# A change to a kernel

A Trainium2 kernel in raw Bass. Each change is traced through the code before it is run; then its result is given, and at the end why.

## The inputs

From the reference program:

~~~python
D_MODEL = 1024
BATCH = 1
SEQ = 256
DEPTH = 2
GRID_W = 64
CTX_LEN = 256
HEAD_DIM = 64
ROPE_PAIRS_PER_AXIS = HEAD_DIM // 4
ROPE_THETA = 10000.0
EPS = 1e-6
Q_BLOCK = 128
NA_HEADS = 8
WIN_ROWS = 8
WIN_COLS = 16
GQA_HEADS = 8
GQA_KV_HEADS = 2
NA_W = NA_HEADS * HEAD_DIM
GQA_Q_W = GQA_HEADS * HEAD_DIM
GQA_KV_W = GQA_KV_HEADS * HEAD_DIM
AB_SPLITS = [NA_W, 2 * NA_W, 3 * NA_W, 3 * NA_W + GQA_Q_W, 3 * NA_W + GQA_Q_W + GQA_KV_W]
AB_IN = 3 * NA_W + GQA_Q_W + 2 * GQA_KV_W
AB_OUT = NA_W + GQA_Q_W
DIFF_HEADS = D_MODEL // (2 * HEAD_DIM)
DIFF_W = DIFF_HEADS * 2 * HEAD_DIM
DIFF_IN = 3 * DIFF_W
N_EXPERTS = 64
TOP_K = 8
D_EXPERT = D_MODEL // 4
ROUTED_SCALE = 2.5
MOE_BLOCK = 128
N_EVEN = (DEPTH + 1) // 2
N_ODD = DEPTH // 2
kernel_name = 'hybrid_na_gqa_diffattn_moe_dit'
_drawn_inputs = setup_inputs
def setup_inputs(seed: int = 0) -> dict:
    key = jax.random.key(seed)
    keys = jax.random.split(key, 29)
    D, E, F = D_MODEL, N_EXPERTS, D_EXPERT
    def normal(i, shape, scale):
        return jax.random.normal(keys[i], shape, jnp.float32) * scale
    def gain(i, shape):
        return 1.0 + normal(i, shape, 0.05)
    return {
        'x': normal(0, (BATCH, SEQ, D), 1.0),
        'c': normal(1, (BATCH, D), 1.0),
        'ctx': normal(2, (BATCH, CTX_LEN, D), 1.0),
        'c_ctx': normal(3, (D,), 1.0),
        'ada_w': normal(4, (DEPTH, D, 6 * D), 0.5 * D ** -0.5),
        'ada_b': normal(5, (DEPTH, 6 * D), 0.02),
        'norm_mix': gain(6, (DEPTH, D)),
        'norm_ffn': gain(7, (DEPTH, D)),
        'ab_w_in': normal(8, (N_EVEN, D, AB_IN), D ** -0.5),
        'ab_w_out': normal(9, (N_EVEN, AB_OUT, D), AB_OUT ** -0.5),
        'na_rpb': normal(10, (N_EVEN, NA_HEADS, 2 * WIN_ROWS - 1, 2 * WIN_COLS - 1), 0.05),
        'gqa_q_gain': gain(11, (N_EVEN, HEAD_DIM)),
        'gqa_k_gain': gain(12, (N_EVEN, HEAD_DIM)),
        'diff_w_in': normal(13, (N_ODD, D, DIFF_IN), D ** -0.5),
        'diff_w_out': normal(14, (N_ODD, DIFF_W, D), DIFF_W ** -0.5),
        'diff_lq1': normal(15, (N_ODD, HEAD_DIM), 0.1),
        'diff_lk1': normal(16, (N_ODD, HEAD_DIM), 0.1),
        'diff_lq2': normal(17, (N_ODD, HEAD_DIM), 0.1),
        'diff_lk2': normal(18, (N_ODD, HEAD_DIM), 0.1),
        'diff_sub_gain': gain(19, (N_ODD, 2 * HEAD_DIM)),
        'router_w': normal(20, (DEPTH, D, E), D ** -0.5),
        'router_bias': normal(21, (DEPTH, E), 0.01),
        'expert_w_gate': normal(22, (DEPTH, E, D, F), D ** -0.5),
        'expert_w_up': normal(23, (DEPTH, E, D, F), D ** -0.5),
        'expert_w_down': normal(24, (DEPTH, E, F, D), F ** -0.5),
        'shared_w_gate': normal(25, (DEPTH, D, F), D ** -0.5),
        'shared_w_up': normal(26, (DEPTH, D, F), D ** -0.5),
        'shared_w_down': normal(27, (DEPTH, F, D), F ** -0.5),
        'final_norm': gain(28, (D,)),
    }
def setup_inputs(seed=0):
    import zlib
    import numpy as np
    out = dict(_drawn_inputs(seed))
    spreads = {}
    factors = {'na_rpb': 8.0,
     'gqa_q_gain': 5.254,
     'gqa_k_gain': 6.732,
     'diff_lk1': 2.781,
     'diff_lk2': 3.674,
     'diff_sub_gain': 3.006}
    for name, (base, spread) in spreads.items():
        noise = np.random.default_rng([zlib.crc32(name.encode()), seed]).standard_normal(out[name].shape)
        drawn = base * np.exp(spread * noise) if base else spread * noise
        out[name] = jnp.asarray(drawn.astype(out[name].dtype))
    for name, factor in factors.items():
        out[name] = (out[name] * factor).astype(out[name].dtype)
    return out
~~~

## The kernel

This version passes the check below. Parts that the changes do not touch are left out, as marked.

~~~python
from contextlib import ExitStack
import numpy as np
import concourse.bass as bass
from concourse import mybir
F32 = mybir.dt.float32
BF16 = mybir.dt.bfloat16
I32 = mybir.dt.int32
ALU = mybir.AluOpType
ACT = mybir.ActivationFunctionType
AX = mybir.AxisListType.X
P = 128
D = 1024
KD = D // P
CTX = 256
LAT = 256
GRID_W = 64
WIN_COLS = 16
WIN_ROWS = 8
HEAD = 64
NA_HEADS = 8
GQA_HEADS = 8
GQA_KV = 2
HEADS = NA_HEADS + GQA_HEADS
DIFF_HEADS = 8
EPS = 1e-6
SCALE = HEAD ** -0.5
E = 64
# ... lines 28 to 31 left out
LAM_INIT = 0.8 - 0.6 * float(np.exp(-0.3))
STREAMS = 2
TILES = (CTX + LAT) // P
# ... lines 35 to 37 left out
NA_ROWS = LAT // GRID_W
REL = NA_ROWS + 2
# ... lines 40 to 42 left out
for _name, _n in (("ident", P), ("flip", P), ("before", P), ("ones", P), ("iota", 512), ("pick", 2),
# ... lines 44 to 56 left out
class Plan:
# ... lines 58 to 61 left out
        assert sorted(set(rank for rank, _ in units)) == list(range(E)) and len(units) == sum(caps)
# ... lines 63 to 67 left out
        for u, (rank, _) in enumerate(self.units):
# ... lines 69 to 80 left out
        for rank, _ in self.units[n * UNITS:(n + 1) * UNITS]:
# ... lines 82 to 93 left out
    def table(self):
        t = {"unit": [rank for rank, _ in self.units] + list(range(E)),
             "base": [1 + UNIT * b for _, b in self.units],
# ... lines 97 to 114 left out
def plan_of_512():
# ... lines 116 to 119 left out
    pairs = [(twos.pop(0), twos.pop(0)) for _ in range(9)]
    middle = later_first(large + [(r,) for r in fours], trios[1:-1], pairs[2:-1])
    groups = pairs[0:2] + trios[0:1] + middle + trios[-1:] + pairs[-1:] + [(twos.pop(0), one)]
    return Plan(caps, WEIGHT_RINGS[0], groups)
def plan_of_256():
# ... lines 125 to 129 left out
    pairs = [(twos.pop(0), twos.pop(0)) for _ in range(2)]
    groups = trios[0:1] + later_first(large, threes, trios[1:-1], pairs) + trios[-1:] + [(twos.pop(0), ones.pop(0))]
# ... lines 132 to 136 left out
def constants():
# ... lines 138 to 142 left out
    flip = np.zeros((P, P))
    for half in range(2):
        for i in range(GRID_W):
            flip[half * GRID_W + i, half * GRID_W + GRID_W - 1 - i] = 1.0
    put("flip", flip)
# ... lines 148 to 159 left out
    t = np.arange(LAT)
    pairs = HEAD // 4
    freq = (np.float32(10000.0) ** (-np.arange(pairs, dtype=np.float32) / np.float32(pairs))).astype(np.float32)
# ... lines 163 to 202 left out
class Stream:
    def __init__(self, nc, wb, a):
# ... lines 205 to 208 left out
        for name, src in (("ada_first", ada[0][:, :, 0:2 * D]), ("ab_w_in", a["ab_w_in"][:, :, AB_FIRST * BLOCK:].rearrange("o (k p) n -> p (o k) n", p=P)),
                          ("ab_w_in_rest", a["ab_w_in"][:, :, 0:AB_FIRST * BLOCK].rearrange("o (k p) n -> p (o k) n", p=P)),
                          ("ada_rest", ada[0][:, :, 2 * D:]), ("ada1", ada[1]), ("ab_w_out", a["ab_w_out"].rearrange("o (k p) n -> p (o k) n", p=P)),
# ... lines 212 to 231 left out
class Core:
    def __init__(self, nc, ctx, a):
# ... lines 234 to 239 left out
        self.mod = sb("mod", [P, 2, 6 * KD, STREAMS])
        self.amp = sb("amp", [P, 2, 2, STREAMS, KD])
        self.hT = sb("hT", [P, KD, TILES * P])
        self.silu = sb("silu", [P, KD, 32])
        self.wb = sb("wb", [P, STREAM, KD * BLOCK])
        self.pool = sb("pool", [P, 5, 2 * D])
        self.stream = Stream(nc, self.wb, a)
        self.ps = ctx.enter_context(nc.psum_tensor("ps", [P, 8, 512], F32))
        self.xn = self.piece(0, 2)
    def c(self, name):
        return self.const[:, CONST[name][0]:CONST[name][1]]
    def piece(self, i, n=1):
        flat = self.pool[:, i:i + n].rearrange("p i c -> p (i c)")
        return flat.rearrange("p (t c) -> p t c", c=512 if n == 1 else D)
    def gate_column(self, layer, which, stream, k):
        return self.mod[:, layer, (2 + 3 * which) * KD + k, stream:stream + 1]
    def shift_column(self, layer, which, stream, k):
        return self.mod[:, layer, 3 * which * KD + k, stream:stream + 1]
class Modulation:
    def __init__(self, core, st, jobs, first, sum_banks, col_banks):
        self.core, self.jobs, self.first = core, jobs, first
        self.sum_banks, self.col_banks = sum_banks, col_banks
        self.part = st.sb("part", [P, 2, BLOCK])
        self.sums_ready, self.part_ready = st.sem("sums_ready"), st.sem("part_ready")
        self.colsum_ready, self.col_done = st.sem("colsum_ready"), st.sem("col_done")
    def used(self, n):
        return self.sums_ready, n + 1
    def pe_sums(self, pe, n):
        core, nc = self.core, self.core.nc
# ... lines 269 to 274 stand in the diff
            mm = nc.tensor.matmul(core.ps[g:g + 32, bank, :], core.silu[:, k, :], w[:, k, :], start=k < 4,
                                  stop=k >= 4, skip_group_check=True, tile_position=(0, g))
        mm.then_inc(self.sums_ready, 1)
    def pe_columns(self, pe, n):
        core, nc = self.core, self.core.nc
        pe.wait_ge(self.part_ready, n + 1)
        if n >= len(self.col_banks):
            pe.wait_ge(self.col_done, n - len(self.col_banks) + 1)
        bank = self.col_banks[n % len(self.col_banks)]
        for j in range(4):
            mm = nc.tensor.matmul(core.ps[:, bank, 2 * j:2 * j + 2], self.part[:, n % 2, j * P:(j + 1) * P],
                                  core.c("pick"), start=True, stop=True)
        mm.then_inc(self.colsum_ready, 1)
    def dve_part(self, dve, n):
        dve.wait_ge(self.sums_ready, n + 1)
        if n >= 2:
            dve.wait_ge(self.colsum_ready, n - 1)
        bank = self.sum_banks[n % len(self.sum_banks)]
        self.core.nc.vector.tensor_copy(self.part[:, n % 2, :], self.core.ps[:, bank, :]).then_inc(self.part_ready, 1)
    def dve_take(self, dve, n):
        dve.wait_ge(self.colsum_ready, n + 1)
        layer, block = self.jobs[n]
        out = self.core.mod[:, layer].rearrange("p j s -> p (j s)")[:, 8 * block:8 * block + 8]
        self.core.nc.vector.tensor_copy(out, self.core.ps[:, self.col_banks[n % len(self.col_banks)],
                                                          0:8]).then_inc(self.col_done, 1)
    def dve_finish(self, dve, link):
        core, nc = self.core, self.core.nc
        dve.wait_ge(self.col_done, len(self.jobs))
        per = BLOCK // P
        for layer in sorted({l for l, _ in self.jobs}):
            mine = [b for l, b in self.jobs if l == layer]
            lo, hi = per * min(mine), per * (max(mine) + 1)
            for s in range(STREAMS):
                m = core.mod[:, layer, lo:hi, s]
                link(nc.vector.tensor_tensor(m, m, core.cols[:, 6 * KD * layer + lo:6 * KD * layer + hi], ALU.add))
            for which in range(2):
# ... lines 311 to 314 left out
                for s in range(STREAMS):
# ... lines 316 to 318 left out
class RowNorm:
    def __init__(self, core, st, tiles):
        self.core, self.tiles = core, tiles
# ... lines 322 to 324 left out
    def act_square(self, act, i):
        self.core.nc.scalar.activation(self.core.xn[:, i, :], self.core.x[:, self.tiles[i], :], ACT.Square,
                                       accum_out=self.ss[:, i:i + 1]).then_inc(self.sq_ready, 1)
# ... lines 328 to 343 left out
def modulation(core, a):
    nc = core.nc
    with Stage(nc, "adaln") as st:
        rows = st.sb("rows", [P, P])
        cond = st.sb("cond", [P, STREAMS, KD])
        tmp = st.sb("tmp", [P, 2, STREAMS * KD])
        const_in, rows_in, cond_in = (st.sem(n) for n in ("const_in", "rows_in", "cond_in"))
        x_in = [st.sem(f"x_in{s}") for s in range(STREAMS)]
        norm = RowNorm(core, st, list(range(TILES)))
        e_ready, silu_ready, rowsT, own = (st.sem(n) for n in ("e_ready", "silu_ready", "rowsT", "own"))
        m = Modulation(core, st, [(0, b) for b in range(MOD_FIRST)], 0, [0, 1, 2, 3], [4, 5])
        with nc.Block() as block:
            @block.sync
            def _(sp):
                sp.dma_start(cond[:, 0, :], a["c_ctx"].rearrange("(p k) -> p k", k=KD)).then_inc(cond_in, 16)
                sp.dma_start(cond[:, 1, :], a["c"].rearrange("o (p k) -> (o p) k", k=KD)).then_inc(cond_in, 16)
                core.stream.feed(sp, 2, 0)
                sp.dma_start(core.const[:], a["consts"][:, 0:CONST_W]).then_inc(const_in, 16)
                sp.dma_start(core.x[:, 0:2], a["ctx"].rearrange("o (t p) d -> p (o t) d", p=P)).then_inc(x_in[0], 16)
                core.stream.feed(sp, 3, 0)
# ... lines 364 to 368 left out
                core.stream.feed(sp, MOD_FIRST, 0, m.used)
                core.stream.feed(sp, MOD_FIRST + STREAM, 0, m.used)
            @block.scalar
            def _(act):
                act.wait_ge(cond_in, 32)
                nc.scalar.activation(tmp[:, 0, :], cond[:].rearrange("p s k -> p (s k)"), ACT.Exp,
                                     scale=-1.0).then_inc(e_ready, 1)
# ... lines 376 to 380 left out
            def _(pe):
                pe.wait_ge(silu_ready, 1)
                for n in range(MOD_FIRST):
                    m.pe_sums(pe, n)
                    if n == 0:
                        pe.wait_ge(const_in, 16)
                    if n >= 1:
                        m.pe_columns(pe, n - 1)
                m.pe_columns(pe, MOD_FIRST - 1)
# ... lines 390 to 392 left out
            def _(dve):
                link = Chain(dve, own)
# ... lines 395 to 398 left out
                nc.vector.tensor_tensor(core.silu[:, :, 0:STREAMS].rearrange("p k s -> p s k"), cond[:],
                                        tmp[:, 0, :].rearrange("p (s k) -> p s k", s=STREAMS),
                                        ALU.mult).then_inc(silu_ready, 1)
                for n in range(MOD_FIRST):
                    m.dve_part(dve, n)
                    if n >= 1:
                        m.dve_take(dve, n - 1)
                    for i in ([n] if n < MOD_FIRST - 2 else range(n, TILES) if n == MOD_FIRST - 2 else []):
                        norm.dve_rows(dve, i)
                m.dve_take(dve, MOD_FIRST - 1)
# ... lines 409 to 411 left out
def norm_transpose(core, layer, which, streams, sync=None):
    nc = core.nc
    name = f"norm{layer}{which}"
    with Stage(nc, name) as st:
        xn = core.xn
        turned, taken = st.sem("turned"), [st.sem("taken_dve"), st.sem("taken_act")]
        items = [(i, s, k) for i, s in enumerate(streams) for k in range(KD)]
        def scaled(n):
            i, s, k = items[n]
            return (core.hT[:, k, s * CTX:s * CTX + CTX], core.ps[:, n % 8, 0:CTX],
                    core.amp[:, layer, which, s, k:k + 1], core.shift_column(layer, which, s, k))
        with nc.Block() as block:
# ... lines 424 to 428 left out
            def _(act):
                for n in range(1, len(items), 2):
                    act.wait_ge(turned, n + 1)
                    out, src, amp, shift = scaled(n)
                    nc.scalar.activation(out, src, ACT.Identity, scale=amp, bias=shift).then_inc(taken[1], 1)
# ... lines 434 to 448 left out
def rotate(nc, link, pairs, tmp, cos, sin):
    heads = pairs.shape[1]
    even, odd = pairs[:, :, :, 0], pairs[:, :, :, 1]
# ... lines 452 to 460 left out
class QKNorm:
    ITEMS = [("q", c) for c in range(4)] + [("k", g) for g in range(GQA_KV)]
    def __init__(self, core, st, a, w):
        self.core, self.a, self.w = core, a, w
# ... lines 465 to 470 left out
        self.gains_in, self.own = st.sem("gains_in"), st.sem("own")
# ... lines 472 to 485 left out
    def act_take(self, act):
        for n in range(1, len(self.ITEMS), 2):
            act.wait_ge(self.turned, n + 1)
            self.core.nc.scalar.copy(*self.place(n)).then_inc(self.taken[1], 1)
    def dve_take(self, dve):
        for n in range(0, len(self.ITEMS), 2):
            dve.wait_ge(self.turned, n + 1)
            self.core.nc.vector.tensor_copy(*self.place(n)).then_inc(self.taken[0], 1)
    def dve_norm(self, dve):
        core, nc = self.core, self.core.nc
        gain, sq, ss, sk, tmp, kdup = self.gain, self.sq, self.ss, self.sk, self.tmp, self.kdup
        q, k = self.w.qb, self.w.kvb[:, :, 0:GQA_KV * HEAD]
        link = Chain(dve, self.own)
        nk = GQA_KV * HEAD
        ksq = kdup[:].rearrange("p t g u d -> p t (g u d)")[:, :, 0:nk]
        nc.vector.tensor_tensor(sq[:], q[:], q[:], ALU.mult)
        link(nc.vector.tensor_tensor(ksq, k, k, ALU.mult))
        nc.vector.tensor_reduce(ss[:, 0, :], sq[:].rearrange("p t (h d) -> p (t h) d", d=HEAD), AX, ALU.add)
        link(nc.vector.tensor_reduce(sk[:, 0, :].rearrange("p (t g) -> p t g", t=TILES),
                                     ksq.rearrange("p t (g d) -> p t g d", d=HEAD), AX, ALU.add))
# ... lines 506 to 512 left out
        for t in range(TILES):
            qt = q[:, t, :].rearrange("p (h d) -> p h d", d=HEAD)
            kt = k[:, t, :].rearrange("p (h d) -> p h d", d=HEAD)
            for x, heads, r, g in ((qt, GQA_HEADS, ss, 0), (kt, GQA_KV, sk, 1)):
# ... lines 517 to 524 left out
            ins = nc.vector.tensor_copy(kdup[:, t], kt.rearrange("p g (o d) -> p g o d", o=1)
# ... lines 526 to 538 left out
def project_even(core, a, w):
# ... lines 540 to 542 left out
    first = core.stream.start["ab_w_in"]
    with Stage(nc, "proj0") as st:
        pad = st.sb("rpb_pad", [NA_HEADS * rows, P])
        rpb_sem, rpb_ready = st.pool_sem("rpb_sem"), st.sem("rpb_ready")
        summed, taken = st.sem("summed"), st.sem("taken")
        blocks = [3, 4, 0, 1, 2]
        items = [(b, j) for b in blocks for j in range(4)]
# ... lines 550 to 554 left out
        with nc.Block() as block:
            @block.sync
            def _(sp):
                qk.load(sp)
                core.stream.feed(sp, core.stream.end["ab_w_in_rest"] + STREAM, first, lambda b: (summed, 4 * b + 4))
            @block.gpsimd
            def _(pool):
# ... lines 562 to 568 left out
                for half in range(2):
                    for h in range(NA_HEADS):
                        start = (h * rows + WIN_ROWS - 1 - 2 - half) * P
                        src = bass.AP(w.rpb_rows.tensor, start, [[1, GRID_W], [P, REL], [1, GRID_W]])
                        pool.dma_start(w.bias[half * GRID_W:(half + 1) * GRID_W, h], src).then_inc(rpb_sem, 16)
                pool.wait_ge(rpb_sem, 32 + 16 * 2 * NA_HEADS)
                m = core.c("na_mask").rearrange("p (o c) -> p o c", o=1).to_broadcast([P, NA_HEADS * REL, GRID_W])
                b = w.bias[:].rearrange("p h u c -> p (h u) c")
                nc.gpsimd.tensor_tensor(b, b, m, ALU.add).then_inc(rpb_ready, 1)
            @block.tensor
            def _(pe):
                for n, (b, j) in enumerate(items):
                    wb = core.stream.take(pe, first + blocks.index(b))
                    if n >= 8:
                        pe.wait_ge(taken, n - 7)
                    for k in range(KD):
                        if b < 2:
                            lhs, rhs = wb[:, k, j * P:(j + 1) * P], core.hT[:, k, :]
                        else:
                            lhs, rhs = core.hT[:, k, j * P:(j + 1) * P], wb[:, k, 0:widths[b]]
                        mm = nc.tensor.matmul(core.ps[:, n % 8, 0:widths[b]], lhs, rhs, start=k == 0,
                                              stop=k == KD - 1)
                    mm.then_inc(summed, 1)
                pe.wait_ge(taken, len(items))
                qk.pe_turn(pe)
            @block.vector
            def _(dve):
                dve.wait_ge(taken, 8)
                qk.dve_norm(dve)
                qk.dve_take(dve)
            @block.scalar
            def _(act):
                for n, (b, j) in enumerate(items):
                    if n == 8:
                        qk.act_root(act)
                    act.wait_ge(summed, n + 1)
                    nc.scalar.activation(target(b, j), core.ps[:, n % 8, 0:widths[b]], ACT.Copy,
                                         scale=SCALE if b == 0 else 1.0).then_inc(taken, 1)
                qk.act_take(act)
def attend_even(core, w):
    nc = core.nc
    with Stage(nc, "attn0") as st:
        p = st.sb("p", [P, 4, 512])
        pn = st.sb("pn", [P, 4, 512])
        pT = st.sb("pT", [P, 4, 4, CTX])
        mx = st.sb("mx", [P, 4, 4])
        scored, max_ready, exp_ready, recip_ready = (
            st.sem(n) for n in ("scored", "max_ready", "exp_ready", "recip_ready"))
# ... lines 617 to 626 stand in the diff
            else:
                eng.wait_ge(norm_pool, n - (n + 1) // 3 + 1)
        def keys(s):
            return CTX if s == 0 else CTX + LAT
        def operands(h):
            base = HEAD * (h % 2)
            if h < NA_HEADS:
                return base, w.qaT[:, h // 2], w.kaT[:, h // 2]
            j = h - NA_HEADS
            return base, w.qbT[:, j // 2], w.kbT[:, j // (GQA_HEADS // GQA_KV)]
        def values(h, kt):
            if h < NA_HEADS:
                return w.va[:, kt, h * HEAD:(h + 1) * HEAD]
            g = (h - NA_HEADS) // (GQA_HEADS // GQA_KV)
            return w.kvb[:, kt, (GQA_KV + g) * HEAD:(GQA_KV + g + 1) * HEAD]
        with nc.Block() as block:
            @block.sync
            def _(sp):
# ... lines 645 to 704 stand in the diff
                def recip(n):
                    dve.wait_ge(exp_ready, n + 1)
# ... lines 707 to 739 stand in the diff
                    if n >= 4:
# ... lines 741 to 758 stand in the diff
                    nk = keys(items[n][1])
                    pool.wait_ge(recip_ready, n + 1)
                    if n >= 4:
                        pool.wait_ge(turned, n - 3)
                    nc.gpsimd.tensor_scalar(pn[:, n % 4, 0:nk], p[:, n % 4, 0:nk], mx[:, n % 4, 3:4], None,
                                            ALU.mult).then_inc(norm_pool, 1)
def project_out(core, layer, which_w, tiles, oT_at, ffn_gate):
    nc = core.nc
    streams = sorted({t // 2 for t in tiles})
    with Stage(nc, f"out{layer}") as st:
        diag = st.sb("diag", [P, len(streams), KD, P])
        grow = st.sb("grow", [P, len(streams), D])
        prod = st.sb("prod", [P, 2, 512])
        diag_ready, spread, gates_ready = st.sem("diag_ready"), st.sem("spread"), st.sem("gates_ready")
        summed, added, own = st.sem("summed"), st.sem("added"), st.sem("own")
        ffn_diag, ffn_spread, ffn_taken = st.sem("ffn_diag"), st.sem("ffn_spread"), st.sem("ffn_taken")
        ffn_bank = lambda i: 6 if i == 0 else 2
        first = core.stream.start[which_w]
        items = [(t, half) for t in tiles for half in range(2)]
        norm = RowNorm(core, st, tiles)
        with nc.Block() as block:
            @block.tensor
            def _(pe):
                def spread_gates(i):
                    pe.wait_ge(diag_ready, i + 1)
# ... lines 784 to 790 left out
                for n, (t, half) in enumerate(items):
                    wo = core.stream.take(pe, first + half)
                    if n >= 6:
                        pe.wait_ge(added, n - 5)
                    for k in range(KD):
                        mm = nc.tensor.matmul(core.ps[:, n % 6, :], core.hT[:, k, oT_at(t)], wo[:, k, :],
                                              start=k == 0, stop=k == KD - 1)
                    mm.then_inc(summed, 1)
# ... lines 799 to 809 left out
            def _(dve):
# ... lines 811 to 819 left out
                for n, (t, half) in enumerate(items):
# ... lines 821 to 826 left out
                    dve.wait_ge(summed, n + 1)
                    dve.wait_ge(gates_ready, len(streams))
                    cols = slice(half * 512, (half + 1) * 512)
                    nc.vector.tensor_tensor(prod[:, n % 2, :], core.ps[:, n % 6, :],
                                            grow[:, streams.index(t // 2), cols], ALU.mult).then_inc(own, 1)
                    dve.wait_ge(own, n + 1)
# ... lines 833 to 838 left out
            def _(act):
# ... lines 840 to 843 left out
                for i in range(len(streams)):
                    act.wait_ge(ffn_spread, i + 1)
                    bank = ffn_bank(i)
                    nc.scalar.copy(ffn_gate[:, i, :].rearrange("p (h c) -> p h c", h=2),
                                   core.ps[:, bank:bank + 2, :]).then_inc(ffn_taken, 1)
class EvenBuffers:
    def __init__(self, core, stack):
# ... lines 851 to 856 left out
        self.bias = sb("na_bias", [P, NA_HEADS, REL, GRID_W])
        self.rpb_rows = nc.dram_tensor("rpb_rows", (NA_HEADS * (2 * WIN_ROWS - 1), P), F32, kind="Internal").ap()
# ... lines 859 to 865 left out
class SharedWeights:
    def __init__(self, core, stack, a, layer):
# ... lines 868 to 872 left out
        self.rw, self.bias, self.table = sb("rw", [P, KD, E]), sb("rbias", [P, E]), sb("table", [P, width])
# ... lines 874 to 878 left out
    def load(self, sp):
        a, layer = self.a, self.layer
        sp.dma_start(self.rw[:], a["router_w"][layer].rearrange("(k p) e -> p k e", p=P)).then_inc(self.rw_in, 16)
        sp.dma_start(self.bias[:], a["router_bias"][layer:layer + 1, :].to_broadcast([P, E])).then_inc(self.bias_in, 16)
# ... lines 883 to 909 left out
def feed_forward(core, r, sw):
    nc = core.nc
    plan, layer, tiles = r.plan, r.layer, r.tiles
    U, R, W = plan.U, plan.R, plan.W
# ... lines 914 to 918 left out
    with Stage(nc, f"ffn{layer}") as st:
# ... lines 920 to 928 left out
        score, picked, work = (scratch(1, 1024 + 256 * i, NT, E) for i in range(3))
# ... lines 930 to 962 left out
        wd = [core.pool[:, 0, :], core.pool[:, 1, :], core.hT[:, 0:4, :].rearrange("p k t -> p (k t)"),
              core.hT[:, 4:8, :].rearrange("p k t -> p (k t)"), sw.wd[:].rearrange("p k d -> p (k d)")]
# ... lines 965 to 978 left out
        hot_ready, info_sum, index_ready, own = (st.sem(n) for n in ("hot_ready", "info_sum", "index_ready", "own"))
# ... lines 980 to 995 left out
        def h(k, i):
            return core.hT[:, k, (t0 + i) * P:(t0 + i + 1) * P]
# ... lines 998 to 1030 left out
        def pe_shared_down(pe, i):
# ... lines 1032 to 1039 left out
            bank = sh_bank(i)
            for half in range(2):
                for k in range(KF):
                    mm = nc.tensor.matmul(core.ps[:, bank + half, :], hidT[:, i % 2, k, :],
                                          sw.wd[:, k, half * 512:(half + 1) * 512], start=k == 0, stop=k == KF - 1)
            mm.then_inc(sh_down, 1)
        def dve_shared_add(dve, i):
# ... lines 1047 to 1051 left out
            bank = sh_bank(i)
            grow = r.ffn_gate[:, r.streams.index(t // 2), :].rearrange("p (h c) -> p h c", h=2)
            nc.vector.tensor_tensor(y[:, i % 2, :].rearrange("p (h c) -> p h c", h=2), core.ps[:, bank:bank + 2, :], grow,
# ... lines 1055 to 1111 left out
        def dve_info(dve, b, link):
# ... lines 1113 to 1117 left out
            nc.vector.tensor_reduce(part[:, 0, 0:m], sums[:, :, 16:18], AX, ALU.add)
# ... lines 1119 to 1121 left out
            link(nc.vector.tensor_reduce(part[:, 1, 0:m], by_seg[:, :, :, 3], AX, ALU.add))
# ... lines 1123 to 1142 left out
        def act_take_x(act, n):
# ... lines 1144 to 1146 left out
            nc.scalar.copy(xT[:, n % 2, 4:8, :].rearrange("p k c -> p (k c)"), core.ps[:, 5, :]).then_inc(xb_ready, 1)
        def pe_gate_up(pe, n):
# ... lines 1149 to 1154 left out
            for k in range(KD):
                for q, lo, width in plan.tiles(n):
                    w = wgu[q % GU].rearrange("p i (k f) -> p k i f", f=F)
                    mm = nc.tensor.matmul(core.ps[lo:lo + width, n % 2, :], xT[:, n % 2, k, lo:lo + width], w[:, k],
                                          start=k == 0, stop=k == KD - 1, skip_group_check=True, tile_position=(0, lo))
# ... lines 1160 to 1183 left out
        def pe_down(pe, n):
# ... lines 1185 to 1187 left out
            for half in range(2):
                if n >= 1:
                    pe.wait_ge((y0_ready, y1_ready)[half], n)
                for k in range(KF):
                    for q, lo, width in plan.tiles(n):
                        mm = nc.tensor.matmul(core.ps[lo:lo + width, 2 + half, :], hidT[:, n % 2, k, lo:lo + width],
                                              wd_at(q % DR, half, k), start=k == 0, stop=k == KF - 1,
                                              skip_group_check=True, tile_position=(0, lo))
# ... lines 1196 to 1202 left out
        def act_y(act, n):
# ... lines 1204 to 1206 left out
            nc.scalar.activation(y[:, n % 2, 512:D], core.ps[:, 3, :], ACT.Copy,
                                 scale=gate[:, n:n + 1]).then_inc(y1_ready, 1)
# ... lines 1209 to 1249 left out
        def fb_dve(dve, b, e, n, link):
# ... lines 1251 to 1260 left out
            nc.vector.tensor_copy(fb_sum[:, 0:3], core.ps[:, 7, 0:3]).then_inc(own, 1)
            dve.wait_ge(own, link.n + 2 * n + 1)
            nc.vector.scalar_tensor_tensor(out=fb_sum[:, 3:4], in0=fb_sum[:, 2:3], scalar=float(TOP_K),
                                           in1=fb_sum[:, 0:1], op0=ALU.mult, op1=ALU.add).then_inc(own, 1)
            dve.wait_ge(own, link.n + 2 * n + 2)
# ... lines 1266 to 1307 left out
        with nc.Block() as block:
# ... lines 1309 to 1338 left out
            def _(act):
                act.wait_ge(logits, 1)
                nc.scalar.activation(score[:].rearrange("p t e -> p (t e)"), core.ps[:, 7, 0:NT * E], ACT.Exp,
                                     scale=-1.0).then_inc(e_ready, 1)
                act_shared_silu(act, 0)
                act.wait_ge(vg_turned, 1)
                nc.scalar.copy(vgT[:], core.ps[:, 6, 0:NT * P]).then_inc(vgT_ready, 1)
# ... lines 1346 to 1368 left out
            def _(dve):
                link = Chain(dve, own)
                info = slot_info
                pairs = NT // 2
# ... lines 1373 to 1452 left out
                base = sw.t("base").rearrange("p (o u) -> p o u", o=1).to_broadcast([P, NT, U])
                nc.vector.tensor_tensor(place_u[:], work_u[:], base, ALU.subtract).then_inc(scratch_free, 1)
# ... lines 1455 to 1570 left out
def combine(core, r):
    nc = core.nc
    tiles, grow = r.tiles, r.ffn_gate
    with Stage(nc, f"combine{r.layer}") as st:
# ... lines 1575 to 1577 left out
        own, summed, pool_own, pool_summed = st.sem("own"), st.sem("summed"), st.sem("pool_own"), st.sem("pool_summed")
        y_view = r.y_rows.rearrange("(t p k) d -> t p k d", p=P, k=TOP_K)
        with nc.Block() as block:
            @block.sync
            def _(sp):
                for i in range(len(tiles)):
                    if i >= 2:
                        sp.wait_ge(summed, i - 1)
# ... lines 1586 to 1595 left out
            def _(dve):
                link = Chain(dve, own)
                for i, t in enumerate(tiles):
# ... lines 1599 to 1606 left out
                    nc.vector.tensor_tensor(core.x[:, t, :], core.x[:, t, :], v[:, 3], ALU.add).then_inc(summed, 1)
                    norm.dve_rows(dve, i)
            @block.scalar
            def _(act):
                for i in range(len(tiles)):
                    act.wait_ge(summed, i + 1)
# ... lines 1613 to 1619 left out
def combine_project(core, r, w):
# ... lines 1621 to 1625 left out
    with Stage(nc, "mix1") as st:
# ... lines 1627 to 1630 left out
        y_used, x_ready, own = st.sem("y_used"), st.sem("x_ready"), st.sem("own")
        sq_ready, var_ready, root_ready, row_ready = (st.sem(n) for n in ("sq", "var", "root", "row"))
        turned, h_dve, h_act = st.sem("turned"), st.sem("h_dve"), st.sem("h_act")
        summed, kv_taken, q_taken = st.sem("summed"), st.sem("kv_taken"), st.sem("q_taken")
        y_view = r.y_rows.rearrange("(t p k) d -> t p k d", p=P, k=TOP_K)
        items = [(t, b) for t in range(TILES) for b in range(kv)] + [(t, kv + b) for t in (2, 3) for b in range(2)]
# ... lines 1637 to 1642 left out
        with nc.Block() as block:
# ... lines 1644 to 1660 left out
            def _(pe):
                def turn(t):
                    pe.wait_ge(row_ready, t + 1)
                    if t >= 1:
                        pe.wait_ge(h_dve, t)
                        pe.wait_ge(h_act, t)
                    for k in range(KD):
                        mm = nc.tensor.transpose(core.ps[:, 6 + k // 4, (k % 4) * P:(k % 4 + 1) * P],
                                                 xn[:, t, k * P:(k + 1) * P], core.c("ident"))
                        if k % 4 == 3:
                            mm.then_inc(turned, 1)
                turn(0)
                for n, (t, b) in enumerate(items):
# ... lines 1674 to 1684 left out
                    mm.then_inc(summed, 1)
            @block.vector
            def _(dve):
# ... lines 1688 to 1722 left out
                for n in range(kv * TILES, len(items)):
                    t, b = items[n]
                    dve.wait_ge(summed, n + 1)
# ... lines 1726 to 1731 left out
            def _(act):
                def square(t):
                    act.wait_ge(x_ready, t + 1)
                    nc.scalar.activation(xn[:, t, :], core.x[:, t, :], ACT.Square,
                                         accum_out=ss[:, t:t + 1]).then_inc(sq_ready, 1)
# ... lines 1737 to 1746 left out
                for t in range(TILES):
                    for b in range(kv):
# ... lines 1749 to 1753 left out
                        act.wait_ge(summed, n + 1)
                        out = (w.k, w.v)[b // 2][:, t, (b % 2) * COLS:(b % 2 + 1) * COLS]
                        nc.scalar.copy(out, core.ps[:, n % 6, :]).then_inc(kv_taken, 1)
def turn_odd(core, a, w):
    nc = core.nc
    with Stage(nc, "turn1") as st:
        lam = st.sb("lam", [P, 4, HEAD])
        dots = st.sb("dots", [P, 4])
        lam_in, own = st.sem("lam_in"), st.sem("own")
        dots_ready, exps_ready = st.sem("dots_ready"), st.sem("exps_ready")
        turned, taken = st.sem("turned"), [st.sem("taken_dve"), st.sem("taken_act")]
        items = [("k", c, 0) for c in range(KD)] + [("k", c, 1) for c in range(KD)] + [("q", c, 1) for c in range(KD)]
        def target(kind, c, s):
            return w.kT[:, c, s * CTX:(s + 1) * CTX] if kind == "k" else w.qT[:, c, :]
        with nc.Block() as block:
# ... lines 1769 to 1784 left out
            def _(act):
                for n in range(1, len(items), 2):
                    act.wait_ge(turned, n + 1)
                    nc.scalar.copy(target(*items[n]), core.ps[:, n % 8, 0:CTX]).then_inc(taken[1], 1)
                act.wait_ge(dots_ready, 1)
                nc.scalar.activation(dots[:, 2:4], dots[:, 0:2], ACT.Exp).then_inc(exps_ready, 1)
            @block.vector
            def _(dve):
                link = Chain(dve, own)
                def take(n):
                    dve.wait_ge(turned, n + 1)
                    nc.vector.tensor_copy(target(*items[n]), core.ps[:, n % 8, 0:CTX]).then_inc(taken[0], 1)
# ... lines 1797 to 1807 left out
def attend_odd(core, w):
    nc = core.nc
    KEYS = CTX + LAT
    with Stage(nc, "attn1") as st:
        p = st.sb("p", [P, 4, 2, KEYS])
        pd = st.sb("pd", [P, 2, KEYS])
        pT = st.sb("pT", [P, 2, 4, P])
        mx = st.sb("mx", [P, 4, 2, 2])
# ... lines 1816 to 1823 left out
        items = [(h, t) for h in range(DIFF_HEADS) for t in range(2)]
        N = len(items)
        with nc.Block() as block:
            @block.tensor
            def _(pe):
                def score(n):
                    h, t = items[n]
                    if n >= 2:
                        pe.wait_ge(exp_ready, n - 1)
                    for c in range(2):
                        base = HEAD * c
                        mm = nc.tensor.matmul(core.ps[:, sc(n) + c, :], w.qT[base:base + HEAD, h, t * P:(t + 1) * P],
                                              w.kT[base:base + HEAD, h, :], start=True, stop=True)
                    mm.then_inc(scored, 1)
                def turn(n):
                    pe.wait_ge(mixed, n + 1)
                    if n >= 2:
                        pe.wait_ge(pT_ready, n - 1)
                    for kt in range(4):
                        mm = nc.tensor.transpose(core.ps[:, 2 + n % 2, kt * P:(kt + 1) * P],
                                                 pd[:, n % 2, kt * P:(kt + 1) * P], core.c("ident"))
                    mm.then_inc(turned, 1)
                def weigh(n):
                    h, t = items[n]
                    pe.wait_ge(pT_ready, n + 1)
                    if n >= 2:
                        pe.wait_ge(o_taken, n - 1)
                    for kt in range(4):
                        mm = nc.tensor.matmul(core.ps[:, 4 + n % 2, 0:P], pT[:, n % 2, kt, :],
                                              w.v[:, kt, h * P:(h + 1) * P], start=kt == 0, stop=kt == 3)
                    mm.then_inc(summed, 1)
# ... lines 1855 to 1862 left out
            def _(act):
                def exps(n):
                    if n >= 4:
                        act.wait_ge(mixed, n - 3)
                    act.wait_ge(max_ready, n + 1)
                    for c in range(2):
                        ins = nc.scalar.activation(p[:, n % 4, c, :], core.ps[:, sc(n) + c, :], ACT.Exp,
                                                   bias=mx[:, n % 4, 1, c:c + 1], accum_out=sm[:, n % 4, c:c + 1])
                    ins.then_inc(exp_ready, 1)
                def take_turned(n):
                    act.wait_ge(turned, n + 1)
                    if n >= 2:
                        act.wait_ge(summed, n - 1)
                    nc.scalar.copy(pT[:, n % 2].rearrange("p k q -> p (k q)"), core.ps[:, 2 + n % 2, :]).then_inc(pT_ready, 1)
                def square_out(n):
# ... lines 1878 to 1882 left out
                    nc.scalar.activation(sq[:, n % 2, :], w.o[:, t, h, :], ACT.Square,
                                         accum_out=w.o_sq[:, at:at + 1]).then_inc(o_squared, 1)
# ... lines 1885 to 1898 left out
            def _(dve):
                def take_max(n):
                    dve.wait_ge(scored, n + 1)
                    if n >= 4:
                        dve.wait_ge(exp_ready, n - 3)
                    nc.vector.tensor_reduce(mx[:, n % 4, 0, :], core.ps[:, sc(n):sc(n) + 2, :], AX, ALU.max).then_inc(max_own, 1)
                    dve.wait_ge(max_own, n + 1)
                    nc.vector.tensor_scalar(mx[:, n % 4, 1, :], mx[:, n % 4, 0, :], -1.0, None, ALU.mult).then_inc(max_ready, 1)
                def recip(n):
                    dve.wait_ge(exp_ready, n + 1)
                    nc.vector.reciprocal(sm[:, n % 4, 2:4], sm[:, n % 4, 0:2]).then_inc(recip_ready, 1)
# ... lines 1910 to 1915 left out
                def take_out(n):
                    h, t = items[n]
                    dve.wait_ge(summed, n + 1)
                    nc.vector.tensor_copy(w.o[:, t, h, :], core.ps[:, 4 + n % 2, 0:P]).then_inc(o_taken, 1)
# ... lines 1920 to 1928 left out
def norm_heads(core, w):
    nc = core.nc
    H = DIFF_HEADS
    with Stage(nc, "subnorm") as st:
        sq = st.sb("sq", [P, 2 * H, 2 * HEAD])
        rs = st.sb("rs", [P, 4, 2 * H])
        own, var_ready, root_ready, o_ready, turned, taken = (
            st.sem(n) for n in ("own", "var_ready", "root_ready", "o_ready", "turned", "taken"))
# ... lines 1937 to 1974 left out
        self.qT, self.kT = sb("qT1", [P, KD, LAT]), sb("kT1", [P, KD, CTX + LAT])
# ... lines 1976 to 2007 left out
        core = Core(nc, ctx, a)
# ... lines 2009 to 2039 left out
~~~

## The check

Each version is built for the chip and then run in the instruction-level simulator with its race detector on. The run must end, and the outputs must be finite and agree with the reference within bounds. A version can fail by a data race, a semaphore race, a deadlock, NaN or inf, wrong values, a read of memory that it has not written, or a refusal by the build. The simulator fills memory that was never written with NaN and refuses most reads of bytes that still belong to an earlier tile.

## Change 1, to the kernel above

~~~diff
--- before.py
+++ after.py
@@ -269,6 +269,8 @@
         w = core.stream.take(pe, self.first + n)
         if n >= len(self.sum_banks):
             pe.wait_ge(self.part_ready, n - len(self.sum_banks) + 1)
+        if n >= 1 and self.sum_banks == self.col_banks:
+            pe.wait_ge(self.col_done, n)
         bank = self.sum_banks[n % len(self.sum_banks)]
         for k in range(KD):
             g = 32 * (k % 4)
@@ -617,10 +619,12 @@
         norm_pool, norm_act = st.sem("norm_pool"), st.sem("norm_act")
         turned, pT_ready, summed, out_done = st.sem("turned"), st.sem("pT_ready"), st.sem("summed"), st.sem("out_done")
         own, rest_own = st.sem("own"), st.sem("rest_own")
-        items = [(h, s, i) for h in range(HEADS) for s in range(STREAMS) for i in range(2)]
+        items = [(2 * c + e, s, i) for c in range(HEADS // 2) for s in range(STREAMS) for i in range(2) for e in range(2)]
+        pairs = len(items) // 2
         rest = Modulation(core, st, [(0, b) for b in range(MOD_FIRST, MOD_BLOCKS)] + [(1, b) for b in range(MOD_BLOCKS)],
-                        core.stream.start["ada_rest"], [6], [7])
-        EVERY = 3
+                        core.stream.start["ada_rest"], [7], [7])
+        jobs = len(rest.jobs)
+        sums_at = {m: [j for j in range(jobs) if j * pairs // jobs == m] for m in range(pairs)}
         def wait_normed(eng, n):
             if n % 3 == 2:
                 eng.wait_ge(norm_act, n // 3 + 1)
@@ -645,60 +649,69 @@
                 core.stream.feed(sp, core.stream.end["ab_w_out"], rest.first, rest.used)
             @block.tensor
             def _(pe):
-                def score(n):
-                    h, s, i = items[n]
+                def score(m):
+                    if m >= 2:
+                        pe.wait_ge(exp_ready, 2 * m - 2)
+                    _, s, i = items[2 * m]
                     t = 2 * s + i
-                    base, qT, kT = operands(h)
-                    if n >= 2:
-                        pe.wait_ge(exp_ready, n - 1)
-                    local = h < NA_HEADS and s == 1
-                    mm = nc.tensor.matmul(core.ps[:, n % 2, 0:keys(s)], qT[base:base + HEAD, t * P:(t + 1) * P],
-                                          kT[base:base + HEAD, 0:keys(s)], start=True, stop=not local,
-                                          skip_group_check=True)
-                    if local:
-                        bias = w.bias[:, h, 2 - 2 * i:2 - 2 * i + NA_ROWS, :].rearrange("p u c -> p (u c)")
-                        mm = nc.tensor.matmul(core.ps[:, n % 2, CTX:CTX + LAT], core.c("flip"), bias, start=False,
-                                              stop=True, skip_group_check=True)
-                    mm.then_inc(scored, 1)
+                    for e in range(2):
+                        h = items[2 * m + e][0]
+                        base, qT, kT = operands(h)
+                        local = h < NA_HEADS and s == 1
+                        mm = nc.tensor.matmul(core.ps[:, 2 * (m % 2) + e, 0:keys(s)], qT[base:base + HEAD, t * P:(t + 1) * P],
+                                              kT[base:base + HEAD, 0:keys(s)], start=True, stop=not local,
+                                              skip_group_check=True)
+                        if not local:
+                            mm.then_inc(scored, 1)
+                    for e in range(2):
+                        h = items[2 * m + e][0]
+                        if h < NA_HEADS and s == 1:
+                            bias = w.bias[:, h, 2 - 2 * i:2 - 2 * i + NA_ROWS, :].rearrange("p u c -> p (u c)")
+                            nc.tensor.matmul(core.ps[:, 2 * (m % 2) + e, CTX:CTX + LAT], core.c("flip"), bias, start=False,
+                                             stop=True, skip_group_check=True).then_inc(scored, 1)
                 def turn(n):
-                    h, s, i = items[n]
                     wait_normed(pe, n)
                     if n >= 2:
                         pe.wait_ge(pT_ready, n - 1)
-                    for kt in range(keys(s) // P):
-                        mm = nc.tensor.transpose(core.ps[:, 2 + n % 2, kt * P:(kt + 1) * P],
+                    for kt in range(keys(items[n][1]) // P):
+                        mm = nc.tensor.transpose(core.ps[:, 4 + n % 2, kt * P:(kt + 1) * P],
                                                  pn[:, n % 4, kt * P:(kt + 1) * P], core.c("ident"))
                     mm.then_inc(turned, 1)
-                def weigh(m):
-                    h, s, _ = items[2 * m]
-                    base = HEAD * (h % 2)
-                    pe.wait_ge(pT_ready, 2 * m + 2)
-                    if m >= 2:
-                        pe.wait_ge(out_done, m - 1)
+                def weigh(g):
+                    s = items[4 * g][1]
+                    pe.wait_ge(pT_ready, 4 * g + 4)
+                    if g >= 1:
+                        pe.wait_ge(out_done, g)
                     for kt in range(keys(s) // P):
-                        mm = nc.tensor.matmul(core.ps[base:base + HEAD, 4 + m % 2, 0:CTX], values(h, kt),
-                                              pT[:, m % 4, kt, :], start=kt == 0, stop=kt == keys(s) // P - 1)
+                        for e in range(2):
+                            h = items[4 * g + e][0]
+                            mm = nc.tensor.matmul(core.ps[HEAD * e:HEAD * (e + 1), 6, 0:CTX],
+                                                  values(h, kt), pT[:, (2 * g + e) % 4, kt, :], start=kt == 0,
+                                                  stop=kt == keys(s) // P - 1, skip_group_check=True,
+                                                  tile_position=(0, HEAD * e))
                     mm.then_inc(summed, 1)
-                N = len(items)
-                for n in range(N + 6):
-                    if n < N:
-                        score(n)
-                    if 4 <= n < N + 4:
-                        turn(n - 4)
-                    if n >= 6 and n % 2 == 1:
-                        weigh((n - 6) // 2)
-                    if n % EVERY == 1 and n // EVERY < len(rest.jobs):
-                        rest.pe_sums(pe, n // EVERY)
-                    if n >= EVERY and n % EVERY == 0 and n // EVERY - 1 < len(rest.jobs):
-                        rest.pe_columns(pe, n // EVERY - 1)
+                for m in range(pairs + 4):
+                    if m < pairs:
+                        score(m)
+                        for j in sums_at[m]:
+                            rest.pe_sums(pe, j)
+                    if 2 <= m < pairs + 2:
+                        turn(2 * m - 4)
+                        turn(2 * m - 3)
+                    if m >= 4 and m % 2 == 0:
+                        weigh((m - 4) // 2)
+                    if m < pairs:
+                        for j in sums_at[m]:
+                            rest.pe_columns(pe, j)
             @block.vector
             def _(dve):
                 def take_max(n):
                     dve.wait_ge(scored, n + 1)
                     if n >= 4:
                         wait_normed(dve, n - 4)
-                    nk = keys(items[n][1])
-                    nc.vector.tensor_reduce(mx[:, n % 4, 0:1], core.ps[:, n % 2, 0:nk], AX, ALU.max).then_inc(own, 1)
+                    bank = 2 * (n // 2 % 2) + n % 2
+                    nc.vector.tensor_reduce(mx[:, n % 4, 0:1], core.ps[:, bank, 0:keys(items[n][1])], AX,
+                                            ALU.max).then_inc(own, 1)
                     dve.wait_ge(own, n + 1)
                     nc.vector.tensor_scalar(mx[:, n % 4, 1:2], mx[:, n % 4, 0:1], -1.0, None,
                                             ALU.mult).then_inc(max_ready, 1)
@@ -707,33 +720,41 @@
                     nc.vector.reciprocal(mx[:, n % 4, 3:4], mx[:, n % 4, 2:3]).then_inc(recip_ready, 1)
                 def take_turned(n):
                     nk = keys(items[n][1])
-                    m = n // 2
+                    g, i, e = n // 4, n // 2 % 2, n % 2
                     dve.wait_ge(turned, n + 1)
-                    if m >= 4:
-                        dve.wait_ge(summed, m - 3)
-                    nc.vector.tensor_copy(pT[:, m % 4, 0:nk // P, (n % 2) * P:(n % 2 + 1) * P],
-                                          core.ps[:, 2 + n % 2, 0:nk].rearrange("p (k q) -> p k q", q=P)
+                    if g >= 2:
+                        dve.wait_ge(summed, g - 1)
+                    nc.vector.tensor_copy(pT[:, (2 * g + e) % 4, 0:nk // P, i * P:(i + 1) * P],
+                                          core.ps[:, 4 + n % 2, 0:nk].rearrange("p (k q) -> p k q", q=P)
                                           ).then_inc(pT_ready, 1)
-                for n in range(len(items) + 4):
-                    if n < len(items):
-                        take_max(n)
-                    if 1 <= n <= len(items):
-                        recip(n - 1)
-                    if n >= 4:
-                        take_turned(n - 4)
-                    if n % EVERY == 2 and n // EVERY < len(rest.jobs):
-                        rest.dve_part(dve, n // EVERY)
-                    if n >= EVERY and n % EVERY == 1 and n // EVERY - 1 < len(rest.jobs):
-                        rest.dve_take(dve, n // EVERY - 1)
+                for m in range(pairs + 2):
+                    if m < pairs:
+                        take_max(2 * m)
+                        take_max(2 * m + 1)
+                        for j in sums_at[m]:
+                            rest.dve_part(dve, j)
+                    for e in range(2):
+                        if m >= 2:
+                            take_turned(2 * m - 4 + e)
+                        if m < pairs:
+                            recip(2 * m + e)
+                    if m < pairs:
+                        for j in sums_at[m]:
+                            rest.dve_take(dve, j)
                 rest.dve_finish(dve, Chain(dve, rest_own))
             @block.scalar
             def _(act):
-                def take_out(m):
-                    h, s, _ = items[2 * m]
-                    base = HEAD * (h % 2)
-                    act.wait_ge(summed, m + 1)
-                    nc.scalar.copy(core.hT[base:base + HEAD, h // 2, s * CTX:(s + 1) * CTX],
-                                   core.ps[base:base + HEAD, 4 + m % 2, 0:CTX]).then_inc(out_done, 1)
+                def take_out(g):
+                    c, s = items[4 * g][0] // 2, items[4 * g][1]
+                    act.wait_ge(summed, g + 1)
+                    nc.scalar.copy(core.hT[:, c, s * CTX:(s + 1) * CTX],
+                                   core.ps[:, 6, 0:CTX]).then_inc(out_done, 1)
+                def exp(n):
+                    nk = keys(items[n][1])
+                    bank = 2 * (n // 2 % 2) + n % 2
+                    act.wait_ge(max_ready, n + 1)
+                    nc.scalar.activation(p[:, n % 4, 0:nk], core.ps[:, bank, 0:nk], ACT.Exp, bias=mx[:, n % 4, 1:2],
+                                         accum_out=mx[:, n % 4, 2:3]).then_inc(exp_ready, 1)
                 def scale(n):
                     nk = keys(items[n][1])
                     act.wait_ge(recip_ready, n + 1)
@@ -741,18 +762,16 @@
                         act.wait_ge(turned, n - 3)
                     nc.scalar.activation(pn[:, n % 4, 0:nk], p[:, n % 4, 0:nk], ACT.Copy,
                                          scale=mx[:, n % 4, 3:4]).then_inc(norm_act, 1)
-                N = len(items)
-                for n in range(N):
-                    nk = keys(items[n][1])
-                    act.wait_ge(max_ready, n + 1)
-                    nc.scalar.activation(p[:, n % 4, 0:nk], core.ps[:, n % 2, 0:nk], ACT.Exp, bias=mx[:, n % 4, 1:2],
-                                         accum_out=mx[:, n % 4, 2:3]).then_inc(exp_ready, 1)
-                    if n >= 2 and (n - 1) % 3 == 2:
-                        scale(n - 1)
-                    if n >= 9 and n % 2 == 1:
-                        take_out((n - 9) // 2)
-                for m in range((N - 1 - 9) // 2 + 1, N // 2):
-                    take_out(m)
+                for m in range(pairs):
+                    exp(2 * m)
+                    exp(2 * m + 1)
+                    for n in (2 * m, 2 * m + 1):
+                        if n % 3 == 2:
+                            scale(n)
+                    if m >= 5 and m % 2 == 1:
+                        take_out((m - 5) // 2)
+                for g in range(pairs // 2 - 2, pairs // 2):
+                    take_out(g)
             @block.gpsimd
             def _(pool):
                 for n in (n for n in range(len(items)) if n % 3 != 2):
~~~

### Trace

1. Hunks in order.
- `pe_sums`: adds a wait on `col_done` when `sum_banks == col_banks`.
- `items`: order becomes (c, s, i, e), with `h = 2c + e`. `pairs = 32`. `rest` moves from banks [6]/[7] to [7]/[7]. `sums_at` replaces `EVERY`.
- PE: `score` handles a pair into banks 0 to 3, `turn` uses banks 4 and 5, and `weigh` handles four items into bank 6 with two column tiles. The loop runs over m.
- DVE: new banks for `take_max`, new `pT` slots and a new loop order.
- ACT: `take_out` copies 128 partitions from bank 6, `exp` uses the new banks, and the loop is new.
- Pool: unchanged.

2. Counts. HEADS is 16, so there are 64 items and 32 pairs. A block is 512 columns (`rest` takes columns from 2*D, and `dve_take` moves 8 values per block), so 12 blocks per layer with 4 taken first give 8 + 12 = 20 jobs. `j * 32 // 20` gives 0, 1, 3, 4, 6, ..., 30: at most one job per m, and the last is j = 19 at m = 30. All 20 are issued by PE and DVE under the same `m < pairs` guard, so `dve_finish` gets `col_done` 20. `EVERY` and `N` have no remaining user in the printed function.

3. Bank 7, shared by sums and columns. Can sums j+1 overwrite columns not yet taken? `pe_sums(j+1)` waits `part_ready >= j+1` and, from the new line, `col_done >= j+1`, which is `dve_take(j)`. Can columns j overwrite sums not yet copied? `pe_columns(j)` waits `part_ready >= j+1`. `dve_take(j)` waits `colsum_ready >= j+1`. Every handover within the bank is therefore fenced. Bits: the first four sums matmuls (`start=k < 4`) hit four different quadrants, so each clears its own and k = 4..7 accumulate there. The column matmuls all start and never accumulate. The `adaln` instance has [0..3] against [4,5], so its condition is false.

4. `score` and banks 0 to 3. Pair m uses banks 2(m%2) and the next one. At m = 2, `exp_ready >= 2` means exps 0 and 1 are done; each exp follows `max_ready`, which follows the reduce through `own`, so both readers of banks 0 and 1 have finished. At m = 31 the wait is 60, items 58 and 59, the pair 29 that used the same banks. Increments: a pair shares c, so both heads are local or neither is. A non-local pair increments on each matmul; a local pair increments only on its bias matmuls, e = 0 first. `scored` reaches 2m+1 when item 2m is complete. The bias uses `start=False` onto columns 256 to 511, already written by the opening 512-column matmul of that bank; the e = 1 opener clears bits only in the other bank. Row tiles 0 and 64 write different banks, as the Trainium skill's PSUM page requires of different row tiles.

5. `turn` and `take_turned`. `turn(n)` writes bank 4 + n%2 after `pT_ready >= n-1`, so `take_turned(n-2)` has read it. With g = n//4, i = n//2%2, e = n%2, item 6 is g = 1, i = 1, e = 0: slot 2, columns 128 to 255. `values` and `take_out` use the same decomposition. Slot reuse at g = 2 (slots 0, 1) waits `summed >= 1`, weigh(0). At g = 15 the slots are 2 and 3, and the wait is 14, weigh(13), their last reader. Closed by `dve.wait_ge(summed, g - 1)`.

6. `weigh`. g = 0 waits `pT_ready >= 4`, all four tiles. Two accumulation groups are open at once in bank 6: does the second start clear the first? By the PSUM page a start clears the bank only in the quadrants written; e = 0 writes partitions 0 to 63 and e = 1 writes 64 to 127, so the regions are disjoint. The two are different column tiles with the full 128 rows, for which sharing a bank is allowed. The single increment is on the last matmul, and the TensorE page states that matmuls complete in program order, so e = 0 is done too. `tile_position=(0, HEAD * e)` matches the output's start partition. Rewriting bank 6 waits `out_done >= g`, take_out(g-1).

7. `take_out(g)` copies 128 partitions to `hT[:, c, s*CTX:...]`; head 2c lies in 0 to 63 and 2c+1 in 64 to 127, the placement of the old `base`, `h // 2`. For g = 15, c = 7 and s = 1. ACT takes g = 0..13 in the loop (m = 5, 7, ..., 31), then 14 and 15. PE weighs at m = 4, 6, ..., 34, g = 0..15.

8. Reuse of `mx`, `p`, `pn`. `take_max(n)` still calls `wait_normed(dve, n - 4)`, so the scaler of n-4 is done with `mx` and `p`; `exp(n)` follows through `max_ready`. `pn` is protected by `turned >= n-3` on both ACT and Pool. ACT runs scales in rising n (2, 5, ..., 62), so the count `n // 3 + 1` names the right item. Pool's loop and its count are unchanged.

9. Deadlock, a middle trip, m = 10.
- PE score(10) needs exps 16 and 17, from ACT trip 8.
- DVE: take_max(20), (21) need norms 16, 17; scale(17) was issued in ACT trip 8, after recip(17) in DVE trip 8.
- DVE part(j), when present, needs sums(j), issued before PE's turns in the same trip.
- PE turn(16), (17) need norms 16, 17 and `pT_ready` up to 16, all from DVE trip 9.
- PE weigh(3) needs `pT_ready >= 16` (DVE trip 9) and `out_done >= 3`, which is take_out(2) in ACT trip 9, needing weigh(2) from PE trip 8.
- ACT scale(20) needs recip(20), which DVE issues after take_turned(16), and `turned >= 17`, which is PE turn(16).
- PE columns need part from the same DVE trip, issued before take_turned; DVE take comes after the recips.

10. Is there a backward edge from DVE's blocking `dve_take` to PE's `weigh`? PE weigh at trip m needs only DVE and ACT trip m-1, so the edge is absent. Trip 0: score(0), sums(0), columns(0) waits for part(0); DVE runs max 0, 1, part(0), recips, take(0). Tail: m = 32 and 33 turn items 60 to 63, m = 34 weighs 15; DVE runs to m = 33 and takes 60 to 63. ACT scale(62) needs turned 59, from PE trip 31. No cycle is found.

11. Stream: blocks are still taken in rising j, and the feed still waits on `sums_ready`. `Stream.take` is left out, but its argument sequence is unchanged. No buffer grows. ACT and DVE read PSUM legally, and Pool touches only SBUF.

12. Weighing: no fault stands. The riskiest new access is the shared bank 7, closed by `pe.wait_ge(self.col_done, n)`; next is bank 6 with two open groups, closed by their disjoint quadrants and `pe.wait_ge(out_done, g)`. The forecast is that the version passes.

Verdict before the run: it passes the check (chance of passing: 91 in 100).

### Result

The version passed the check. It also gave the right result on a Trainium2 chip.

## Why change 1 passed

A near version failed with a data race:

~~~text
PsumBankConflict: PSUM bank conflict (core 0): PE WRITE(ps) and the earlier Activation READ(ps) both use PSUM bank 6, partitions 0-31, and nothing orders them: the earlier instruction is Activation instruction #59 and engine PE is only synchronized with Activation instructions through #56.
Prior Instruction I-2550 : ACT TensorCopy wait:S[attn0_summed]>=1 out=[dt.float32@hT_set:[[4096, 128], [1, 256]]] in=[dt.float32@ps_set+3072:[[4096, 128], [1, 256]]]  update:S[attn0_out_done]++1
[cut]
~~~

From that version to this one:

~~~diff
--- before.py
+++ after.py
@@ -681,10 +681,10 @@
                     s = items[4 * g][1]
                     pe.wait_ge(pT_ready, 4 * g + 4)
-                    if g >= 2:
-                        pe.wait_ge(out_done, g - 1)
+                    if g >= 1:
+                        pe.wait_ge(out_done, g)
                     for kt in range(keys(s) // P):
                         for e in range(2):
                             h = items[4 * g + e][0]
-                            mm = nc.tensor.matmul(core.ps[HEAD * e:HEAD * (e + 1), 6, (g % 2) * CTX:(g % 2 + 1) * CTX],
+                            mm = nc.tensor.matmul(core.ps[HEAD * e:HEAD * (e + 1), 6, 0:CTX],
                                                   values(h, kt), pT[:, (2 * g + e) % 4, kt, :], start=kt == 0,
                                                   stop=kt == keys(s) // P - 1, skip_group_check=True,
@@ -749,5 +749,5 @@
                     act.wait_ge(summed, g + 1)
                     nc.scalar.copy(core.hT[:, c, s * CTX:(s + 1) * CTX],
-                                   core.ps[:, 6, (g % 2) * CTX:(g % 2 + 1) * CTX]).then_inc(out_done, 1)
+                                   core.ps[:, 6, 0:CTX]).then_inc(out_done, 1)
                 def exp(n):
                     nk = keys(items[n][1])
~~~

The riskiest place is bank 6, now the only bank for `weigh`'s output: PE writes it and ACT reads it. `weigh(g)` begins with `if g >= 1: pe.wait_ge(out_done, g)`, so take_out(g-1) has finished its read before the first matmul of group g.

The near version gave the groups two column halves, `(g % 2) * CTX`, and waited only `out_done >= g - 1` from g = 2. That orders reuse of the same columns, but leaves take_out(g-1) free to run beside weigh(g). Its message shows this: the prior ACT instruction waits `attn0_summed >= 1` and reads from `ps_set+3072`, bank 6 column 0, so it is take_out(0). The unordered PE write is weigh(1), by elimination: in this stage only `weigh` writes bank 6, take_out(0) itself waits for weigh(0), and weigh(2) waits `out_done >= 1`, while weigh(1) then had no `out_done` wait at all.

The deciding rule, in the message and on the Trainium skill's PSUM page, is that two engines conflict by bank and quadrant, disjoint columns included. The page says that such pairs raise an error on the chip; no chip run of the near version is shown.

Inside bank 6 the two open groups stay apart because partitions 0 to 63 and 64 to 127 are different quadrants. Bank 7 is kept right by `pe.wait_ge(self.col_done, n)` together with the `part_ready` waits.

The trace in hindsight. The forecast was right. Step 6 decided it: it names the `out_done >= g` wait as the guard of bank 6, and that is the line the near version weakened. Step 3 closes bank 7 and steps 9 and 10 the waits across engines. Recounted: 20 jobs, the last at m = 30; take_out 0 to 13 inside ACT's loop, 14 and 15 after it; weigh(15) at m = 34. Two details are off, and neither changes the forecast. Step 9 says that what turn(16) and turn(17) need comes all from DVE trip 9, but only the `pT_ready` counts do: norm 16 comes from Pool and norm 17 from ACT's trip 8, after the recips of DVE trip 8. Step 5 credits `values` with the split by item, but `values` takes a head, and the split stands in `weigh`. Step 11 rested on the left-out `Stream.take`; the pass settles that for the simulator, and the chip run gave the right result.

To carry over. When a change shares one PSUM bank and quadrant between a TensorE writer and a ScalarE reader, check that each new write waits for the previous group's read, since separate column halves do not separate the two engines.
